# A change to a kernel

A Trainium2 kernel in Tile for eight cores. Each change is traced through the code before it is run; then its result is given, and at the end why.

## The inputs

From the reference program:

~~~python
D_MODEL = 1024
BATCH = 1
SEQ = 1024
DEPTH = 1
HEAD_DIM = 64
A_HEADS = 8
A_WIDTH = A_HEADS * HEAD_DIM
B_HEADS = 8
B_WIDTH = B_HEADS * HEAD_DIM
B_KV = 2
B_HPG = B_HEADS // B_KV
KV_W = B_KV * HEAD_DIM
N_GATES = B_HEADS * 3
CHUNK = 128
L_CMP = 32
STRIDE_CMP = 16
CMP_HIDDEN = 256
L_SEL = 64
N_SEL = 16
WIN = 512
Q_BLOCK = 128
ROPE_THETA = 10000.0
N_GROUPS = 4
EXPERTS_PER_GROUP = 4
N_EXPERTS = N_GROUPS * EXPERTS_PER_GROUP
TOP_K_IN_GROUP = 2
D_FF_EXPERT = 512
D_PLE = 256
EPS = 1e-6
NEG = -1e30
FORCE = 1e6
OFF_Q = 2 * A_WIDTH
OFF_KV = OFF_Q + B_WIDTH
OFF_GATE = OFF_KV + 6 * KV_W
D_IN = OFF_GATE + N_GATES
kernel_name = 'hymba_gmlp_nsa_hiermoe_ple'
~~~

The reference program's inputs, by name, type and shape, before any split over the cores:

~~~text
x: bfloat16 [1, 1024, 1024]
p: bfloat16 [1, 1, 1024, 256]
norm_mix: bfloat16 [1, 1024]
w_in: bfloat16 [1, 1024, 2328]
gmlp_v_norm: bfloat16 [1, 512]
gmlp_w_s: bfloat16 [1, 8, 128, 128]
gmlp_b_s: bfloat16 [1, 8, 128]
cmp_pe_k: bfloat16 [1, 32, 64]
cmp_w1_k: bfloat16 [1, 2048, 256]
cmp_w2_k: bfloat16 [1, 256, 64]
cmp_pe_v: bfloat16 [1, 32, 64]
cmp_w1_v: bfloat16 [1, 2048, 256]
cmp_w2_v: bfloat16 [1, 256, 64]
out_norm_a: bfloat16 [1, 512]
out_norm_b: bfloat16 [1, 512]
w_o: bfloat16 [1, 1024, 1024]
norm_moe: bfloat16 [1, 1024]
router_group: bfloat16 [1, 1024, 4]
router_expert: bfloat16 [1, 1024, 16]
moe_w_gate: bfloat16 [1, 16, 1024, 512]
moe_w_up: bfloat16 [1, 16, 1024, 512]
moe_w_down: bfloat16 [1, 16, 512, 1024]
norm_ple: bfloat16 [1, 1024]
w_ple_proj: bfloat16 [1, 256, 1024]
w_ple_gate: bfloat16 [1, 1024, 1024]
norm_final: bfloat16 [1024]
~~~

## The kernel

This version passes the check below. Parts that the changes do not touch are left out, as marked.

~~~python
import numpy as np
import ml_dtypes
import concourse.bass as bass
from concourse import mybir
F32 = mybir.dt.float32
F16 = mybir.dt.float16
BF = mybir.dt.bfloat16
ACT = mybir.ActivationFunctionType
ALU = mybir.AluOpType
AX = mybir.AxisListType
# ... lines 11 to 16 stand in the diff
        "p": (None, None, c8, None),
        "gmlp_v_norm": (None, c8),
        "gmlp_w_s": (None, c8, None, None),
        "gmlp_b_s": (None, c8, None),
        "moe_w_gate": (None, None, None, c8),
        "moe_w_up": (None, None, None, c8),
        "moe_w_down": (None, None, c8, None),
    }
def _consts():
    P = 128
    ident = np.eye(P, dtype=np.float32)
    f16 = {}
    f16["ident"] = ident
    A = np.zeros((P, 64), np.float32)
    B = np.zeros((P, 64), np.float32)
    for m in range(64):
        A[m, m] = 1.0
        if m < 32:
            B[m + 32, m] = -1.0
        else:
            B[m - 32, m] = 1.0
    A2 = np.roll(A, 64, axis=0)
    B2 = np.roll(B, 64, axis=0)
    f16["qA"], f16["qB"] = A * 0.125, B * 0.125
    f16["kcA"], f16["kcB"] = np.concatenate([A2, A2], 1), np.concatenate([B2, B2], 1)
    f16["ksA"], f16["ksB"] = A, B
    f16["kwA"], f16["kwB"] = A2, B2
    inv = 1.0 / (10000.0 ** (np.arange(32, dtype=np.float64) / 32.0))
    ang = np.arange(1024, dtype=np.float64)[None, :] * inv[np.arange(P) % 32][:, None]
    f16["cos"], f16["sin"] = np.cos(ang), np.sin(ang)
    bf = {}
    bf["ident"] = ident
    q = np.arange(P)[:, None]
    k = np.arange(P)[None, :]
    bf["maskC"] = np.where(k <= q, 0.0, NEGV)
    bf["maskW"] = np.where(k > q, 0.0, NEGV)
    t = np.arange(1024)
    end = np.arange(63) * 16 + 31
    mc = np.where(end[None, :] <= t[:, None], 0.0, NEGV)
    mcp = np.full((1024, 64), NEGV)
    mcp[:, :63] = mc
    bf["maskP"] = mcp.reshape(8, P, 64).transpose(1, 0, 2).reshape(P, 512)
    mt = np.zeros((P, 1024))
# ... lines 60 to 85 stand in the diff
        sb = es.enter_context(tc.sbuf_pool(name="sb", bufs=1))
        wk = es.enter_context(tc.sbuf_pool(name="wk", bufs=2))
        ps = es.enter_context(tc.psum_pool(name="ps", bufs=1))
        def psA(dt=F32, shape=(128, 1024)):
            return ps.tile(list(shape), dt, tag="A", name="psA", bufs=2)
        def psB(dt=F32, shape=(128, 512)):
            return ps.tile(list(shape), dt, tag="B", name="psB", bufs=4)
        mh = sb.tile([128, 128], F32, name="mh")
        nc.gpsimd.memset(mh[:], -0.5)
        def rstd(dst, src):
            nc.vector.tensor_scalar_add(dst, src, EPS)
            nc.gpsimd.tensor_tensor(dst, dst, mh[:, 0:dst.shape[1]], ALU.pow)
        x_sb = sb.tile([128, 8, 1024], BF, name="x_sb", tag="s0")
        w_in = ins["w_in"][0].rearrange("(k p) c -> p k c", p=128)
        wFr = sb.tile([128, 8, 384], BF, name="wFr", tag="a")
        wTr = sb.tile([128, 8, 195], BF, name="wTr", tag="c")
# ... lines 102 to 108 stand in the diff
        def kb(n, rows=128):
            o, w = obf[n]
            return KB[0:rows, o:o + w]
        xr = ins["x"][0].rearrange("(n p) d -> p n d", p=128)
        nc.sync.dma_start(out=x_sb[:, 0:2], in_=xr[:, 0:2])
        nc.sync.dma_start(out=K16[:], in_=d16[:, :])
        nc.sync.dma_start(out=gmix[:], in_=ins["norm_mix"][0].rearrange("(k p) -> p k", p=128))
        def wslice(dst, off, n):
            nc.sync.dma_start(out=dst, in_=w_in[:, :, bass.ds(off, n)])
        wslice(wFr[:, :, 0:64], pid * 64 + 1024, 64)
        wslice(wFr[:, :, 64:128], kvo + 1536, 64)
        wslice(wFr[:, :, 128:192], kvo + 1536 + 2 * 128, 64)
        wslice(wFr[:, :, 192:256], kvo + 1536 + 4 * 128, 64)
        wslice(wFr[:, :, 256:320], pid * 64, 64)
        wslice(wFr[:, :, 320:384], kvo + 1536 + 128, 64)
        wslice(wTr[:, :, 0:64], pid * 64 + 512, 64)
        wslice(wTr[:, :, 64:128], kvo + 1536 + 3 * 128, 64)
        wslice(wTr[:, :, 128:192], kvo + 1536 + 5 * 128, 64)
        wslice(wTr[:, :, 192:195], pid * 3 + 2304, 3)
# ... lines 128 to 134 stand in the diff
        nc.sync.dma_start(out=bsr[:], in_=ins["gmlp_b_s"][0])
        gvb = sb.tile([128, 64], BF, name="gvb")
        nc.sync.dma_start(out=gvb[:], in_=ins["gmlp_v_norm"][0:1, :].to_broadcast([128, 64]))
        w1t = sb.tile([128, 2, 16, 256], BF, name="w1t", tag="s3")
        w1 = {"k": w1t[:, 0], "v": w1t[:, 1]}
        w2 = {}
        peT = {}
        for kv in "kv":
            t = sb.tile([16, 128], BF, name="pe" + kv)
            nc.sync.dma_start(out=t[:], in_=ins["cmp_pe_" + kv][0].rearrange("(l two) d -> l (two d)", two=2))
            peT[kv] = t
            nc.sync.dma_start(out=w1[kv], in_=ins["cmp_w1_" + kv][0].rearrange("(l p) h -> p l h", p=128))
# ... lines 147 to 149 left out
        nc.sync.dma_start(out=xown[:], in_=ins["x"][0, bass.ds(pid * 128, 128), :])
        wor = sb.tile([128, 8, 1024], BF, name="wor", tag="s2")
        nc.sync.dma_start(out=wor[0:64], in_=ins["w_o"][0, 0:512, :].rearrange("(h d) c -> d h c", d=64))
        nc.sync.dma_start(out=wor[64:128], in_=ins["w_o"][0, 512:1024, :].rearrange("(h d) c -> d h c", d=64))
        gcat = sb.tile([128, 8], BF, name="gcat")
        with nc.allow_non_contiguous_dma("gain layout"):
            nc.sync.dma_start(out=gcat[0:64], in_=ins["out_norm_a"][0].rearrange("(h d) -> d h", d=64))
            nc.sync.dma_start(out=gcat[64:128], in_=ins["out_norm_b"][0].rearrange("(h d) -> d h", d=64))
        gmoe = sb.tile([128, 8], BF, name="gmoe")
        nc.sync.dma_start(out=gmoe[:], in_=ins["norm_moe"][0].rearrange("(p k) -> p k", k=8))
        gple = sb.tile([128, 8], BF, name="gple")
        nc.sync.dma_start(out=gple[:], in_=ins["norm_ple"][0].rearrange("(p k) -> p k", k=8))
        rr = sb.tile([128, 8, 20], BF, name="rr")
        nc.sync.dma_start(out=rr[:, :, 0:4], in_=ins["router_group"][0].rearrange("(p k) e -> p k e", k=8))
        nc.sync.dma_start(out=rr[:, :, 4:20], in_=ins["router_expert"][0].rearrange("(p k) e -> p k e", k=8))
        wF = sb.tile([128, 8, 384], F16, name="wF", tag="b")
        wT = sb.tile([128, 8, 195], F16, name="wT", tag="d")
        gm32 = sb.tile([128, 8], F32, name="gm32")
# ... lines 168 to 174 stand in the diff
        for n in range(8):
            junk = wk.tile([128, 1024], BF, name="junk")
            nc.scalar.activation(junk[:], x_sb[:, n], ACT.Square, scale=1.0 / 32.0, accum_out=ssx[:, n:n + 1])
            rstd(rsx[:, n:n + 1], ssx[:, n:n + 1])
            xn = wk.tile([128, 1024], F16, name="xn")
            nc.vector.tensor_scalar_mul(xn[:], x_sb[:, n], rsx[:, n:n + 1])
            pt = psB(F16, (128, 8, 128))
            for k in range(8):
                nc.tensor.transpose(pt[:, k], xn[:, k * 128:(k + 1) * 128], k16("ident"))
            nc.any.tensor_copy(xT[:, :, n * 128:(n + 1) * 128], pt[:])
        qs = sb.tile([64, 1024], F16, name="qs", tag="g")
        kcS = sb.tile([128, 1056], F16, name="kcS", tag="e")
        vcS = sb.tile([128, 1056], F16, name="vcS", tag="f")
        ks = sb.tile([64, 1024], F16, name="ks", tag="h")
        kw = sb.tile([64, 1024], F16, name="kw", tag="i")
        uT = sb.tile([64, 1024], F16, name="uT")
        for S in (kcS, vcS):
            nc.vector.memset(S[64:128, 1023:1024], 0.0)
        cos, sin = k16("cos"), k16("sin")
        def projF(u, half):
            pz = psB()
            for k in range(8):
                nc.tensor.matmul(pz[:], lhsT=wF[:, k, u * 128:(u + 1) * 128],
                                 rhs=xT[:, k, half * 512:(half + 1) * 512], start=(k == 0), stop=(k == 7))
            return pz
        def rot(pz, half):
            sl = slice(half * 512, (half + 1) * 512)
            t1 = wk.tile([128, 512], F16, name="t1")
            t2 = wk.tile([128, 512], F16, name="t2")
            nc.vector.tensor_mul(t1[:], pz[:], cos[:, sl])
            nc.vector.tensor_mul(t2[:], pz[:], sin[:, sl])
            return t1, t2
        def rmm(name, t1, t2):
            A, B = k16(name + "A"), k16(name + "B")
            M = A.shape[1]
            pr = psB()
# ... lines 211 to 213 left out
        def shifted(S, half, pr):
            lo = half * 512
            nc.scalar.copy(S[0:64, lo:lo + 512], pr[0:64])
            if half == 0:
                nc.scalar.copy(S[64:128, 0:511], pr[64:128, 1:512])
            else:
                nc.scalar.copy(S[64:128, 511:1023], pr[64:128])
        for half in range(2):
            sl = slice(half * 512, (half + 1) * 512)
            pz = projF(0, half)
            t1, t2 = rot(pz, half)
# ... lines 225 to 227 left out
            shifted(kcS, half, pr)
            pz = projF(1, half)
            t1, t2 = rot(pz, half)
            pr = rmm("ks", t1, t2)
            nc.scalar.copy(ks[:, sl], pr[0:64])
            pr = rmm("kw", t1, t2)
            nc.scalar.copy(kw[:, sl], pr[0:64])
            pz = projF(2, half)
            nc.scalar.activation(uT[:, sl], pz[0:64], ACT.Gelu_apprx_tanh)
            lo = half * 512
            nc.vector.tensor_copy(vcS[0:64, sl], pz[64:128])
            if half == 0:
                nc.vector.tensor_copy(vcS[64:128, 0:511], pz[64:128, 1:512])
            else:
                nc.vector.tensor_copy(vcS[64:128, 511:1023], pz[64:128])
        vg = sb.tile([128, 8, 64], F32, name="vg")
        va = sb.tile([128, 8, 2, 65], F16, name="va")
        gates = sb.tile([128, 8, 3], F32, name="gates")
        ssv = sb.tile([128, 8], F32, name="ssv")
        nc.vector.memset(va[:, :, :, 64:65], 1.0)
        for n in range(8):
            pz = psB()
            for k in range(8):
                nc.tensor.matmul(pz[:, 0:195], lhsT=xT[:, k, n * 128:(n + 1) * 128], rhs=wT[:, k],
                                 start=(k == 0), stop=(k == 7))
            nc.scalar.activation(vg[:, n], pz[:, 0:64], ACT.Gelu_apprx_tanh)
            nc.scalar.activation(gates[:, n], pz[:, 192:195], ACT.Tanh, scale=0.5)
            nc.vector.tensor_copy(va[:, n, :, 0:64], pz[:, 64:192].rearrange("p (b d) -> p b d", b=2))
            jv = wk.tile([128, 64], F32, name="jv")
            nc.vector.scalar_tensor_tensor(jv[:], vg[:, n], 1.0 / 512.0, vg[:, n], ALU.mult, ALU.mult,
                                           accum_out=ssv[:, n:n + 1])
        nc.vector.tensor_scalar(gates[:], gates[:], 0.5, 0.5, ALU.mult, ALU.add)
        ssall = sb.tile([128, 8, 8], F32, name="ssall")
        with tc.collective(replica_groups=GROUPS, shared_outs=[ssall[:]], sems=1) as cc:
            (recv,) = cc.sems
            cc.remote_dma_broadcast_einops(ssall[:], ssv[:], remote_sem=recv, repeat="R p f -> S p R f")
            cc.wait_inc(recv, 16, acquire=[ssall[:]])
        wgu = sb.tile([128, 2, 16, 8, 64], BF, name="wgu")
        wd = sb.tile([128, 8, 1024], BF, name="wd")
        for e in range(16):
            nc.sync.dma_start(out=wgu[:, 0, e], in_=ins["moe_w_gate"][0, e].rearrange("(p k) f -> p k f", k=8))
            nc.sync.dma_start(out=wgu[:, 1, e], in_=ins["moe_w_up"][0, e].rearrange("(p k) f -> p k f", k=8))
        for e in range(2):
            nc.sync.dma_start(out=wd[64 * e:64 * e + 64], in_=ins["moe_w_down"][0].rearrange("(pr two) f d -> two f pr d", two=2)[e])
        kc = sb.tile([64, 64], F16, name="kc")
        vc = sb.tile([64, 65], F16, name="vc")
        nc.vector.memset(vc[:, 64:65], 1.0)
        for kv, S in (("k", kcS), ("v", vcS)):
            pp = psB(BF, (128, 16))
            nc.tensor.transpose(pp[:], peT[kv][:], kb("ident", 16)[:, 0:16])
            nc.vector.tensor_copy(S[:, 1024:1056:2], pp[:])
            g = sb.tile([128, 2, 63], F16, name="gc" + kv)
            for hh in range(2):
                ph = psB(F32, (128, 65))
                for l in range(16):
                    nc.tensor.matmul(ph[:], lhsT=w1[kv][:, l, hh * 128:(hh + 1) * 128],
                                     rhs=S[:, 2 * l:2 * l + 1025:16], start=(l == 0), stop=(l == 15))
                bc = wk.tile([128, 1], F32, name="bc")
                nc.vector.tensor_copy(bc[:], ph[:, 64:65])
                nc.scalar.activation(g[:, hh], ph[:, 0:63], ACT.Gelu_apprx_tanh, bias=bc[:])
            po = psB(F32, (64, 64))
            if kv == "k":
                for hh in range(2):
                    nc.tensor.matmul(po[:, 0:63], lhsT=w2[kv][:, hh], rhs=g[:, hh], start=(hh == 0), stop=(hh == 1))
                nc.vector.tensor_copy(kc[:, 0:63], po[:, 0:63])
            else:
                for hh in range(2):
                    nc.tensor.matmul(po[0:63], lhsT=g[:, hh], rhs=w2[kv][:, hh], start=(hh == 0), stop=(hh == 1))
                nc.vector.tensor_copy(vc[0:63, 0:64], po[0:63])
        catT = sb.tile([128, 1024], F16, name="catT")
        pw = psB(BF, (128, 128))
        nc.tensor.transpose(pw[:], wsr[:], kb("ident"))
        wsT = sb.tile([128, 128], BF, name="wsT")
        nc.vector.tensor_mul(wsT[:], pw[:], kb("trilT"))
        rsv = sb.tile([128, 8], F32, name="rsv")
        nc.vector.reduce_sum(rsv[:], ssall[:].rearrange("p r n -> p n r"), axis=AX.X)
        rstd(rsv[:], rsv[:])
        vn = sb.tile([128, 8, 64], F16, name="vn")
        for n in range(8):
            nc.vector.scalar_tensor_tensor(vn[:, n], vg[:, n], rsv[:, n:n + 1], gvb[:], ALU.mult, ALU.mult)
        for half in range(2):
            pm = psB(F32, (64, 512))
# ... lines 310 to 316 stand in the diff
            qi = qs[:, i * 128:(i + 1) * 128]
            nm = wk.tile([128, 3], F32, name="nm")
            nm16 = wk.tile([128, 3], F16, name="nm16")
            j0 = max(0, i - 4)
            blocks = {0: list(range(0, i + 1)), 1: list(range(j0, i + 1))}
            for b, K in ((0, ks), (1, kw)):
                js = blocks[b]
                S = psA()
                c = 0
                w = len(js) * 128
                while c < w:
# ... lines 328 to 330 left out
                    nc.tensor.matmul(S[:, c:c + cw], lhsT=qi, rhs=K[:, js[0] * 128 + c:js[0] * 128 + c + cw],
                                     start=True, stop=not (has_diag or has_far))
                    if has_far:
                        nc.tensor.matmul(S[:, 0:128], lhsT=kb("ident"), rhs=kb("maskW"), start=False,
                                         stop=not has_diag)
                    if has_diag:
                        nc.tensor.matmul(S[:, w - 128:w], lhsT=kb("ident"), rhs=kb("maskC"), start=False, stop=True)
                    c += cw
                nc.vector.tensor_reduce(nm[:, b:b + 1], S[:, 0:w], AX.X, ALU.max, negate=True)
            Sc = psB()
            nc.tensor.matmul(Sc[:, 0:63], lhsT=qi, rhs=kc[:, 0:63], start=True, stop=False)
            nc.tensor.matmul(Sc[:, 0:63], lhsT=kb("ident"), rhs=kb("maskP")[:, i * 64:i * 64 + 63], start=False, stop=True)
            nc.vector.tensor_reduce(nm[:, 2:3], Sc[:, 0:63], AX.X, ALU.max, negate=True)
            nc.vector.tensor_scalar_min(nm16[:], nm[:], 60000.0)
            po = psB(F32, (128, 3, 65))
            for b, K in ((0, ks), (1, kw)):
                js = blocks[b]
                nb = nm16[:, b:b + 1].to_broadcast([128, 128])
                PT = wk.tile([128, 8, 128], F16, name="PT")
                for c in range(0, len(js), 4):
                    part = js[c:c + 4]
                    ST = psB()
                    for a, j in enumerate(part):
                        o = ST[:, a * 128:(a + 1) * 128]
                        masked = j == i or (b == 1 and j == i - 4)
                        nc.tensor.matmul(o, lhsT=K[:, j * 128:(j + 1) * 128], rhs=qi, start=True, stop=False)
                        nc.tensor.matmul(o, lhsT=nb, rhs=k16("ident"), start=False, stop=not masked)
                        if masked:
                            nc.tensor.matmul(o, lhsT=kb("maskC" if j == i else "maskW"), rhs=kb("ident"),
                                             start=False, stop=True)
                    nc.scalar.activation(PT[:, c:c + len(part)], ST[:, 0:len(part) * 128].rearrange("p (a q) -> p a q", q=128), ACT.Exp)
                for a, j in enumerate(js):
                    nc.tensor.matmul(po[:, b], lhsT=PT[:, a], rhs=va[:, j, b], start=(a == 0), stop=(a == len(js) - 1))
            STc = psB()
            nc.tensor.matmul(STc[0:63, 0:128], lhsT=kc[:, 0:63], rhs=qi, start=True, stop=False)
            nc.tensor.matmul(STc[0:63, 0:128], lhsT=nm16[:, 2:3].to_broadcast([128, 63]), rhs=k16("ident"), start=False, stop=False)
            nc.tensor.matmul(STc[0:63, 0:128], lhsT=kb("ident", 63)[:, 0:63], rhs=kb("maskPT", 63)[:, i * 128:(i + 1) * 128], start=False, stop=True)
            PTc = wk.tile([64, 128], F16, name="PTc")
            nc.scalar.activation(PTc[0:63], STc[0:63, 0:128], ACT.Exp)
            nc.tensor.matmul(po[:, 2], lhsT=PTc[0:63], rhs=vc[0:63], start=True, stop=True)
            co = wk.tile([128, 3], F32, name="co")
            nc.vector.tensor_scalar_max(co[:], po[:, :, 64], 1e-30)
            nc.vector.reciprocal(co[:], co[:])
            nc.vector.tensor_mul(co[:, 0:2], co[:, 0:2], gates[:, i, 1:3])
            nc.vector.tensor_mul(co[:, 2:3], co[:, 2:3], gates[:, i, 0:1])
            oa_ = wk.tile([128, 64], F32, name="oa_")
            oq = wk.tile([128, 64], F16, name="oq")
            nc.vector.tensor_scalar_mul(oa_[:], po[:, 0, 0:64], co[:, 0:1])
            nc.vector.scalar_tensor_tensor(oa_[:], po[:, 1, 0:64], co[:, 1:2], oa_[:], ALU.mult, ALU.add)
            nc.vector.scalar_tensor_tensor(oq[:], po[:, 2, 0:64], co[:, 2:3], oa_[:], ALU.mult, ALU.add)
            pt = psB(F16, (128, 128))
            nc.tensor.transpose(pt[64:128], oq[:], k16("ident"))
            nc.scalar.copy(catT[64:128, i * 128:(i + 1) * 128], pt[64:128])
        wpg = sb.tile([128, 8, 1024], BF, name="wpg", tag="s3")
        nc.sync.dma_start(out=wpg[:], in_=ins["w_ple_gate"][0].rearrange("(p k) c -> p k c", k=8))
        wpp = sb.tile([128, 2, 1024], BF, name="wpp")
        nc.sync.dma_start(out=wpp[:], in_=ins["w_ple_proj"][0].rearrange("(a p) c -> p a c", p=128))
        pown = sb.tile([128, 256], BF, name="pown")
        nc.sync.dma_start(out=pown[:], in_=ins["p"][0, 0])
        gfb = sb.tile([128, 1024], BF, name="gfb", tag="i")
        nc.sync.dma_start(out=gfb[:], in_=ins["norm_final"][None, :].to_broadcast([128, 1024]))
        rc = sb.tile([128, 8, 128], F16, name="rc")
        with tc.collective(replica_groups=GROUPS, shared_outs=[rc[:]], sems=1) as cc:
            (recv,) = cc.sems
            cc.remote_dma_broadcast_einops(rc[:], catT[:].rearrange("p (s t) -> p s t", s=8), remote_sem=recv,
                                           rearrange="R p S f -> S p R f")
# ... lines 397 to 419 stand in the diff
            ss = sb.tile([128, 1], F32, name="ss" + nm_)
            rs = sb.tile([128, 1], F32, name="rs" + nm_)
            junk = wk.tile([128, 1024], BF, name="junk")
            nc.scalar.activation(junk[:], src, ACT.Square, scale=1.0 / 32.0, accum_out=ss[:])
            rstd(rs[:], ss[:])
            return rs
        rs1 = norm_rstd(h32[:], "h")
        hn = sb.tile([128, 1024], F32, name="hn", tag="f0")
        nc.vector.tensor_scalar_mul(hn[:], h32[:], rs1[:])
        hnT32 = sb.tile([128, 8, 128], F32, name="hnT32", tag="f1")
        gmo32 = sb.tile([128, 8], F32, name="gmo32")
# ... lines 431 to 445 stand in the diff
        pL = psB(F32, (128, 20))
        for k in range(8):
            nc.tensor.matmul(pL[:], lhsT=hnT32[:, k], rhs=rr32[:, k], start=(k == 0), stop=(k == 7))
        lg = sb.tile([128, 20], F32, name="lg")
        nc.vector.tensor_copy(lg[:], pL[:])
        gm = sb.tile([128, 1], F32, name="gm")
        nc.vector.tensor_reduce(gm[:], lg[:, 0:4], AX.X, ALU.max)
        ngm = sb.tile([128, 1], F32, name="ngm")
        nc.vector.tensor_scalar_mul(ngm[:], gm[:], -1.0)
# ... lines 455 to 462 stand in the diff
        m8 = sb.tile([128, 8], F32, name="m8")
        lmf = lm[:].rearrange("p a b -> p (a b)")
        nc.vector.max(m8[:], lmf)
        nm1 = sb.tile([128, 1], F32, name="nm1")
        nc.vector.tensor_scalar_mul(nm1[:], m8[:, 0:1], -1.0)
        ee = sb.tile([128, 16], F32, name="ee")
        nc.scalar.activation(ee[:], lmf, ACT.Exp, bias=nm1[:])
        cm = sb.tile([128, 16], F32, name="cm")
        s2 = sb.tile([128, 1], F32, name="s2")
# ... lines 472 to 511 stand in the diff
            nc.tensor.transpose(pq[:, a], pown[:, a * 128:(a + 1) * 128], kb("ident"))
        pTt = sb.tile([128, 2, 128], BF, name="pTt")
        nc.vector.tensor_copy(pTt[:], pq[:])
        pp = psA()
        for half in range(2):
            for a in range(2):
                nc.tensor.matmul(pp[:, half * 512:(half + 1) * 512], lhsT=pTt[:, a], rhs=wpp[:, a, half * 512:(half + 1) * 512],
                                 start=(a == 0), stop=(a == 1))
# ... lines 520 to 528 stand in the diff
        rs2 = norm_rstd(h2[:], "p")
        hp = sb.tile([128, 1024], BF, name="hp", tag="c")
        nc.vector.tensor_scalar_mul(hp[:], h2[:], rs2[:])
        pT2 = psB(BF, (128, 8, 128))
        for k in range(8):
            nc.tensor.transpose(pT2[:, k], hp[:, k::8], kb("ident"))
        hpT = sb.tile([128, 8, 128], BF, name="hpT", tag="d")
        gpl32 = sb.tile([128, 8], F32, name="gpl32")
        nc.vector.tensor_copy(gpl32[:], gple[:])
        nc.vector.tensor_mul(hpT[:], pT2[:], gpl32[:, :, None].to_broadcast([128, 8, 128]))
        pg = psA()
        for half in range(2):
            for k in range(8):
                nc.tensor.matmul(pg[:, half * 512:(half + 1) * 512], lhsT=hpT[:, k], rhs=wpg[:, k, half * 512:(half + 1) * 512],
# ... lines 543 to 549 left out
        nc.vector.scalar_tensor_tensor(fo[:], h2[:], rs3[:], gfb[:], ALU.mult, ALU.mult)
        fA = sb.tile([128, 8, 1024], BF, name="fA", tag="s0")
        with tc.collective(replica_groups=GROUPS, shared_outs=[fA[:]], sems=1) as cc:
            (recv,) = cc.sems
            cc.remote_dma_broadcast_einops(fA[:], fo[:], remote_sem=recv, repeat="R p f -> S p R f")
            cc.wait_inc(recv, 16, acquire=[fA[:]])
        nc.sync.dma_start(out=outs[0][0].rearrange("(n p) d -> p n d", p=128), in_=fA[:])
~~~

## The check

Each version is built for the chip and then run in the instruction-level simulator with its race detector on. The run must end, and the outputs must be finite and agree with the reference within bounds. A version can fail by a data race, a semaphore race, a deadlock, NaN or inf, wrong values, a read of memory that it has not written, or a refusal by the build. The simulator fills memory that was never written with NaN and refuses most reads of bytes that still belong to an earlier tile. Tile gives a tile its slot at its first write; tiles of one tag take their slots in the order in which the code first writes them, while other ready work may be reordered; a deadlock over slots is found when the kernel is built.

## Change 1, to the kernel above

~~~diff
--- before.py
+++ after.py
@@ -11,6 +11,7 @@
 GROUPS = [list(range(8))]
 EPS = 1e-6
 NEGV = -1e30
+NT = 11
 def input_shard_spec():
     c8 = ("core_a", "core_b", "hbm")
     return {
@@ -60,26 +61,37 @@
     mt[:63] = mc.T
     bf["maskPT"] = mt
     bf["trilT"] = (q <= k).astype(np.float32)
-    blk = np.zeros((P, P))
-    blk[:64, :64] = 1.0 / 512
-    blk[64:, 64:] = 1.0 / 512
+    blk = np.zeros((P, 2))
+    blk[:64, 0] = 1.0 / 512
+    blk[64:, 1] = 1.0 / 512
     bf["blk"] = blk
-    bf["ones"] = np.ones((P, 64))
+    bf["ones"] = np.ones((P, P))
+    bf["U"] = (q < k).astype(np.float32)
+    f16["iota"] = np.broadcast_to(np.arange(P), (P, P))
+    f16["iota16"] = np.broadcast_to(np.arange(P) % 16, (P, P))
+    f16["E"] = (q % 16 == k % 16).astype(np.float32)
+    f16["E2"] = (q // 16 == np.arange(8)[None, :]).astype(np.float32)
+    f32 = {}
+    f32["ident"] = ident
+    f32["tok"] = np.arange(8)[None, :] * 128 + q
+    f32["m128"] = np.broadcast_to(np.arange(8) * 128, (P, 8))
+    f32["iota11"] = np.broadcast_to(np.arange(NT), (P, NT))
+    f32["one"] = np.ones((P, 4))
     def pack(d, dt):
         off, cols = {}, 0
         for n, a in d.items():
             off[n] = (cols, a.shape[1])
             cols += a.shape[1]
         return np.ascontiguousarray(np.concatenate(list(d.values()), 1).astype(dt)), off
-    return pack(f16, np.float16), pack(bf, ml_dtypes.bfloat16)
+    return pack(f16, np.float16), pack(bf, ml_dtypes.bfloat16), pack(f32, np.float32)
 def kernel(tc, ins, outs):
     nc = tc.nc
-    (c16, o16), (cbf, obf) = _consts()
+    (c16, o16), (cbf, obf), (c32, o32) = _consts()
     pid = nc.partition_id()
     kvo = nc.s_assert_within(pid >> 2, 0, 1) * 64
     d16 = nc.inline_tensor(c16, name="const16")
     dbf = nc.inline_tensor(cbf, name="constbf")
-    did = nc.inline_tensor(np.eye(128, dtype=np.float32), name="const32")
+    did = nc.inline_tensor(c32, name="const32")
     import contextlib
     es = contextlib.ExitStack()
     with es:
@@ -102,7 +114,10 @@
         gmix = sb.tile([128, 8], BF, name="gmix")
         K16 = sb.tile([128, c16.shape[1]], F16, name="K16")
         KB = sb.tile([128, cbf.shape[1]], BF, name="KB")
-        id32 = sb.tile([128, 128], F32, name="id32")
+        K32 = sb.tile([128, c32.shape[1]], F32, name="K32")
+        def k32(n):
+            o, w = o32[n]
+            return K32[:, o:o + w]
         def k16(n, rows=128):
             o, w = o16[n]
             return K16[0:rows, o:o + w]
@@ -128,7 +143,7 @@
         for i in range(1, 4):
             nc.sync.dma_start(out=x_sb[:, 2 * i:2 * i + 2], in_=xr[:, 2 * i:2 * i + 2])
         nc.sync.dma_start(out=KB[:], in_=dbf[:, :])
-        nc.sync.dma_start(out=id32[:], in_=did[:, :])
+        nc.sync.dma_start(out=K32[:], in_=did[:, :])
         wsr = sb.tile([128, 128], BF, name="wsr")
         nc.sync.dma_start(out=wsr[:], in_=ins["gmlp_w_s"][0, 0])
         bsr = sb.tile([1, 128], BF, name="bsr")
@@ -168,7 +183,7 @@
         nc.vector.tensor_copy(gm32[:], gmix[:])
         for k in range(8):
             nc.vector.tensor_scalar_mul(wF[:, k], wFr[:, k], gm32[:, k:k + 1])
-            nc.gpsimd.tensor_scalar_mul(wT[:, k], wTr[:, k], gm32[:, k:k + 1])
+            nc.vector.tensor_scalar_mul(wT[:, k], wTr[:, k], gm32[:, k:k + 1])
         xT = sb.tile([128, 8, 1024], F16, name="xT", tag="s1")
         ssx = sb.tile([128, 8], F32, name="ssx")
         rsx = sb.tile([128, 8], F32, name="rsx")
@@ -310,7 +325,7 @@
             for j in range(4):
                 n = half * 4 + j
                 nc.tensor.matmul(pm[:, j * 128:(j + 1) * 128], lhsT=vn[:, n], rhs=wsT[:], start=True, stop=False)
-                nc.tensor.matmul(pm[:, j * 128:(j + 1) * 128], lhsT=kb("ones", 1), rhs=bsr[:], start=False, stop=True)
+                nc.tensor.matmul(pm[:, j * 128:(j + 1) * 128], lhsT=kb("ones", 1)[:, 0:64], rhs=bsr[:], start=False, stop=True)
             sl = slice(half * 512, (half + 1) * 512)
             nc.vector.tensor_mul(catT[0:64, sl], pm[:], uT[:, sl])
         for i in range(8):
@@ -397,23 +412,25 @@
             cc.wait_inc(recv, 16, acquire=[rc[:]])
         gc32 = sb.tile([128, 8], F32, name="gc32")
         nc.vector.tensor_copy(gc32[:], gcat[:])
-        wo = sb.tile([128, 8, 1024], F16, name="wo", tag="s1")
-        for h in range(8):
-            nc.gpsimd.tensor_scalar_mul(wo[:, h], wor[:, h], gc32[:, h:h + 1])
         sq = sb.tile([128, 8, 128], BF, name="sq", tag="e")
         nc.vector.tensor_mul(sq[:], rc[:], rc[:])
-        pss = psB(F32, (128, 128))
+        pss = psB(F32, (128, 2))
         for h in range(8):
-            nc.tensor.matmul(pss[:], lhsT=kb("blk"), rhs=sq[:, h], start=(h == 0), stop=(h == 7))
-        rsc = sb.tile([128, 128], F32, name="rsc")
-        rstd(rsc[:], pss[:])
+            nc.tensor.matmul(pss[:], lhsT=sq[:, h], rhs=kb("blk"), start=(h == 0), stop=(h == 7))
+        rc2 = sb.tile([128, 2], F32, name="rc2")
+        rstd(rc2[:], pss[:])
+        rc16 = sb.tile([128, 2, 64], F16, name="rc16")
+        nc.vector.tensor_copy(rc16[:], rc2[:, :, None].to_broadcast([128, 2, 64]))
+        prb = psB(F32, (128, 128))
+        nc.tensor.matmul(prb[:], lhsT=rc16[:].rearrange("p a b -> p (a b)"), rhs=k16("ident"), start=True, stop=True)
         catn = sb.tile([128, 8, 128], F16, name="catn", tag="f")
-        nc.vector.tensor_mul(catn[:], rc[:], rsc[:, None, :].to_broadcast([128, 8, 128]))
+        for h in range(8):
+            nc.vector.scalar_tensor_tensor(catn[:, h], rc[:, h], gc32[:, h:h + 1], prb[:], ALU.mult, ALU.mult)
         pH = psA()
         for half in range(2):
             for h in range(8):
                 nc.tensor.matmul(pH[:, half * 512:(half + 1) * 512], lhsT=catn[:, h],
-                                 rhs=wo[:, h, half * 512:(half + 1) * 512], start=(h == 0), stop=(h == 7))
+                                 rhs=wor[:, h, half * 512:(half + 1) * 512], start=(h == 0), stop=(h == 7))
         h32 = sb.tile([128, 1024], F32, name="h32", tag="b")
         nc.vector.tensor_add(h32[:], pH[:], xown[:])
         def norm_rstd(src, nm_):
@@ -431,15 +448,15 @@
         nc.vector.tensor_copy(gmo32[:], gmoe[:])
         pT = psA(F32, (128, 8, 128))
         for k in range(8):
-            nc.tensor.transpose(pT[:, k], hn[:, k::8], id32[:])
+            nc.tensor.transpose(pT[:, k], hn[:, k::8], k32("ident"))
         nc.vector.tensor_mul(hnT32[:], pT[:], gmo32[:, :, None].to_broadcast([128, 8, 128]))
-        hnTb = sb.tile([128, 8, 128], BF, name="hnTb", tag="g")
-        nc.vector.tensor_copy(hnTb[:], hnT32[:])
-        hnA = sb.tile([128, 8, 8, 128], BF, name="hnA", tag="s0")
+        hnTb = sb.tile([128, 128, 8], BF, name="hnTb", tag="g")
+        nc.vector.tensor_copy(hnTb[:].rearrange("p t k -> p k t"), hnT32[:])
+        hnA = sb.tile([128, 1024, 8], BF, name="hnA", tag="s0")
         with tc.collective(replica_groups=GROUPS, shared_outs=[hnA[:]], sems=1) as cc:
             (recv,) = cc.sems
-            cc.remote_dma_broadcast_einops(hnA[:].rearrange("p r k t -> p r (k t)"), hnTb[:].rearrange("p k t -> p (k t)"), remote_sem=recv,
-                                           repeat="R p f -> S p R f")
+            cc.remote_dma_broadcast_einops(hnA[:].rearrange("p (r t) k -> p r (t k)", r=8), hnTb[:].rearrange("p t k -> p (t k)"),
+                                           remote_sem=recv, repeat="R p f -> S p R f")
             cc.wait_inc(recv, 16, acquire=[hnA[:]])
         rr32 = sb.tile([128, 8, 20], F32, name="rr32")
         nc.vector.tensor_copy(rr32[:], rr[:])
@@ -455,8 +472,14 @@
         eg = sb.tile([128, 4], F32, name="eg")
         sg_ = sb.tile([128, 1], F32, name="sg_")
         nc.scalar.activation(eg[:], lg[:, 0:4], ACT.Exp, bias=ngm[:], accum_out=sg_[:])
+        rt = sb.tile([128, 8], F32, name="rt")
+        ge = sb.tile([128, 4], F32, name="ge")
+        nc.vector.tensor_scalar(ge[:], lg[:, 0:4], gm[:], None, ALU.is_ge)
+        gs = sb.tile([128, 4], F32, name="gs")
+        nc.vector.tensor_tensor_scan(gs[:], k32("one"), ge[:], 0.0, ALU.mult, ALU.add)
+        nc.vector.scalar_tensor_tensor(rt[:, 0:4], gs[:], 1.5, ge[:], ALU.is_lt, ALU.mult)
         pen = sb.tile([128, 4], F32, name="pen")
-        nc.vector.tensor_scalar(pen[:], lg[:, 0:4], gm[:], -1e30, ALU.is_lt, ALU.mult)
+        nc.vector.tensor_scalar(pen[:], rt[:, 0:4], 1.0, 1e30, ALU.subtract, ALU.mult)
         lm = sb.tile([128, 4, 4], F32, name="lm")
         nc.vector.tensor_tensor(lm[:], lg[:, 4:20].rearrange("p (a b) -> p a b", a=4),
                                 pen[:, :, None].to_broadcast([128, 4, 4]), ALU.add)
@@ -472,40 +495,118 @@
         nc.vector.scalar_tensor_tensor(cm[:], lmf, m8[:, 1:2], ee[:], ALU.is_ge, ALU.mult, accum_out=s2[:])
         nc.vector.tensor_mul(s2[:], s2[:], sg_[:])
         nc.vector.reciprocal(s2[:], s2[:])
-        nc.vector.tensor_scalar_mul(cm[:], cm[:], s2[:])
-        cmA = sb.tile([128, 8, 16], F32, name="cmA")
-        with tc.collective(replica_groups=GROUPS, shared_outs=[cmA[:]], sems=1) as cc:
+        c4 = sb.tile([128, 4], F32, name="c4")
+        nc.vector.reduce_sum(c4[:], cm[:].rearrange("p (a b) -> p b a", a=4), axis=AX.X)
+        nc.vector.tensor_scalar_mul(rt[:, 4:8], c4[:], s2[:])
+        rtA = sb.tile([128, 8, 8], F32, name="rtA")
+        with tc.collective(replica_groups=GROUPS, shared_outs=[rtA[:]], sems=1) as cc:
             (recv,) = cc.sems
-            cc.remote_dma_broadcast_einops(cmA[:], cm[:], remote_sem=recv, repeat="R p f -> S p R f")
-            cc.wait_inc(recv, 16, acquire=[cmA[:]])
-        yA = sb.tile([128, 8, 1024], BF, name="yA", tag="s1")
+            cc.remote_dma_broadcast_einops(rtA[:], rt[:], remote_sem=recv, repeat="R p f -> S p R f")
+            cc.wait_inc(recv, 16, acquire=[rtA[:]])
+        I32 = mybir.dt.int32
+        U16 = mybir.dt.uint16
+        M9 = sb.tile([128, 9, 4], BF, name="M9")
+        nc.vector.memset(M9[:, 8], 0.0)
+        nc.vector.tensor_copy(M9[:, 0:8], rtA[:, :, 0:4])
+        pR = psB(F32, (128, 9, 4))
+        nc.tensor.matmul(pR[:], lhsT=kb("U"), rhs=M9[:], start=True, stop=False)
         for r in range(8):
-            py = psA()
-            for g in range(4):
-                p1 = psB(F32, (128, 2, 4, 64))
-                for k in range(8):
-                    nc.tensor.matmul(p1[:], lhsT=hnA[:, r, k], rhs=wgu[:, :, 4 * g:4 * g + 4, k, :], start=(k == 0), stop=(k == 7))
-                sg = wk.tile([128, 4, 64], F32, name="sg")
-                nc.scalar.activation(sg[:], p1[:, 0], ACT.Silu)
-                nc.vector.tensor_mul(sg[:], sg[:], cmA[:, r, 4 * g:4 * g + 4, None].to_broadcast([128, 4, 64]))
-                hd = wk.tile([128, 4, 64], BF, name="hd")
-                nc.vector.tensor_mul(hd[:], p1[:, 1], sg[:])
-                pt = psB(BF, (128, 2, 128))
-                hdf = hd[:].rearrange("p a b -> p (a b)")
+            nc.tensor.matmul(pR[:, r + 1:9], lhsT=kb("ones"), rhs=M9[:, r:r + 1].to_broadcast([128, 8 - r, 4]),
+                             start=False, stop=(r == 7))
+        cmp = sb.tile([128, 4, 8], F32, name="cmp")
+        nc.vector.tensor_tensor(cmp[:], pR[:, 8, :, None].to_broadcast([128, 4, 8]),
+                                k32("m128")[:, None, :].to_broadcast([128, 4, 8]), ALU.is_gt)
+        nt = sb.tile([128, 4], F32, name="nt")
+        nc.vector.reduce_sum(nt[:], cmp[:], axis=AX.X)
+        cs = sb.tile([128, 4], F32, name="cs")
+        nc.vector.tensor_tensor_scan(cs[:], k32("one"), nt[:], 0.0, ALU.mult, ALU.add)
+        gcmp = sb.tile([128, NT, 3], F32, name="gcmp")
+        nc.vector.tensor_tensor(gcmp[:], k32("iota11")[:, :, None].to_broadcast([128, NT, 3]),
+                                cs[:, None, 0:3].to_broadcast([128, NT, 3]), ALU.is_ge)
+        gj = sb.tile([128, NT], F32, name="gj")
+        nc.vector.reduce_sum(gj[:], gcmp[:], axis=AX.X)
+        gji = sb.tile([128, NT], I32, name="gji")
+        nc.vector.tensor_copy(gji[:], gj[:])
+        base = sb.tile([128, 4], F32, name="base")
+        nc.vector.tensor_sub(base[:], cs[:], nt[:])
+        sl4 = sb.tile([128, 8, 4], F32, name="sl4")
+        nc.vector.scalar_tensor_tensor(sl4[:], base[:, None, :].to_broadcast([128, 8, 4]), 128.0, pR[:, 0:8], ALU.mult, ALU.add)
+        nc.vector.tensor_mul(sl4[:], sl4[:], rtA[:, :, 0:4])
+        slot = sb.tile([128, 8], F32, name="slot")
+        nc.vector.reduce_sum(slot[:], sl4[:], axis=AX.X)
+        si = sb.tile([128, 8], I32, name="si")
+        nc.vector.tensor_copy(si[:], slot[:])
+        sp = sb.tile([128, 4, 8], I32, name="sp")
+        nc.vector.tensor_single_scalar(sp[:, 0], si[:], 15, ALU.bitwise_and)
+        nc.vector.tensor_single_scalar(sp[:, 1], si[:], 4, ALU.arith_shift_right)
+        nc.vector.tensor_single_scalar(sp[:, 2], si[:], 127, ALU.bitwise_and)
+        nc.vector.tensor_single_scalar(sp[:, 3], si[:], 7, ALU.arith_shift_right)
+        sf = sb.tile([128, 4, 8], F32, name="sf")
+        nc.vector.tensor_copy(sf[:], sp[:])
+        Aw = sb.tile([128, 8, 128], F16, name="Aw")
+        Cw = sb.tile([128, 8, 88], F16, name="Cw")
+        Ap = sb.tile([128, 8, 128], F16, name="Ap")
+        pI = psB(F32, (128, 88))
+        for r in range(8):
+            nc.vector.tensor_scalar(Aw[:, r], k16("iota16"), sf[:, 0, r:r + 1], None, ALU.is_equal)
+            nc.vector.tensor_scalar(Cw[:, r], k16("iota")[:, 0:88], sf[:, 1, r:r + 1], k32("tok")[:, r:r + 1], ALU.is_equal, ALU.mult)
+            nc.tensor.matmul(pI[:], lhsT=Aw[:, r], rhs=Cw[:, r], start=(r == 0), stop=(r == 7))
+        idx = sb.tile([128, 88], U16, name="idx")
+        nc.vector.tensor_scalar_mul(idx[:], pI[:], 4.0)
+        J = sb.tile([128, 8, NT], F16, name="J")
+        nc.vector.tensor_tensor(J[:], k32("iota11")[:, None, :].to_broadcast([128, 8, NT]),
+                                sf[:, 3, :, None].to_broadcast([128, 8, NT]), ALU.is_equal)
+        Cp = sb.tile([128, 8, NT, 4], F16, name="Cp")
+        nc.vector.tensor_tensor(Cp[:], J[:, :, :, None].to_broadcast([128, 8, NT, 4]),
+                                rtA[:, :, None, 4:8].to_broadcast([128, 8, NT, 4]), ALU.mult)
+        pC = psB(F32, (128, NT, 4))
+        for r in range(8):
+            nc.vector.tensor_scalar(Ap[:, r], k16("iota"), sf[:, 2, r:r + 1], None, ALU.is_equal)
+            nc.tensor.matmul(pC[:], lhsT=Ap[:, r], rhs=Cp[:, r], start=(r == 0), stop=(r == 7))
+        cS = sb.tile([128, NT, 4], F32, name="cS")
+        nc.vector.tensor_copy(cS[:], pC[:])
+        S8 = sb.tile([128, 8, 8], F16, name="S8")
+        nc.vector.tensor_tensor(S8[:], k16("E2")[:, None, :].to_broadcast([128, 8, 8]), slot[:, :, None].to_broadcast([128, 8, 8]), ALU.mult)
+        pU = psB(F32, (128, 64))
+        nc.tensor.matmul(pU[:], lhsT=k16("E"), rhs=S8[:], start=True, stop=True)
+        idxU = sb.tile([128, 64], U16, name="idxU")
+        nc.vector.tensor_scalar_mul(idxU[:], pU[:], 4.0)
+        yT = sb.tile([128, NT * 128, 8], BF, name="yT")
+        hnV = hnA[:].rearrange("p t k -> p (t k)").bitcast(F32).rearrange("p (t k) -> p t k", k=4)
+        for j in range(NT):
+            gr = nc.tensor.value_load(gji[0:1, j:j + 1], min_val=0, max_val=3)
+            xg = wk.tile([128, 128, 8], BF, name="xg", bufs=3)
+            nc.gpsimd.indirect_copy(xg[:].rearrange("p t k -> p (t k)").bitcast(F32).rearrange("p (t k) -> p t k", k=4), hnV,
+                                    idx[:, 8 * j:8 * j + 8], True)
+            p1 = psB(F32, (128, 2, 4, 64))
+            for k in range(8):
+                nc.tensor.matmul(p1[:], lhsT=xg[:, :, k], rhs=wgu[:, :, bass.ds(gr * 4, 4), k, :], start=(k == 0), stop=(k == 7))
+            sg = wk.tile([128, 4, 64], F32, name="sg")
+            nc.scalar.activation(sg[:], p1[:, 0], ACT.Silu)
+            nc.vector.tensor_mul(sg[:], sg[:], cS[:, j, :, None].to_broadcast([128, 4, 64]))
+            hd = wk.tile([128, 4, 64], BF, name="hd")
+            nc.vector.tensor_mul(hd[:], p1[:, 1], sg[:])
+            pt = psB(BF, (128, 2, 128))
+            hdf = hd[:].rearrange("p a b -> p (a b)")
+            for a in range(2):
+                nc.tensor.transpose(pt[:, a], hdf[:, a * 128:(a + 1) * 128], kb("ident"))
+            hT = wk.tile([128, 2, 128], BF, name="hT")
+            nc.any.tensor_copy(hT[:], pt[:])
+            py = psA(F32, (128, 8, 128))
+            for kk in range(8):
                 for a in range(2):
-                    nc.tensor.transpose(pt[:, a], hdf[:, a * 128:(a + 1) * 128], kb("ident"))
-                hT = wk.tile([128, 2, 128], BF, name="hT")
-                nc.any.tensor_copy(hT[:], pt[:])
-                for a in range(2):
-                    for half in range(2):
-                        nc.tensor.matmul(py[:, half * 512:(half + 1) * 512], lhsT=hT[:, a],
-                                         rhs=wd[:, 2 * g + a, half * 512:(half + 1) * 512],
-                                         start=(g == 0 and a == 0), stop=(g == 3 and a == 1))
-            nc.any.tensor_copy(yA[:, r], py[:])
-        yr = sb.tile([128, 8, 1024], BF, name="yr", tag="s2")
+                    nc.tensor.matmul(py[:, kk], lhsT=wd[:, bass.ds(gr * 2 + a, 1), kk * 128:(kk + 1) * 128].rearrange("p a b -> p (a b)"), rhs=hT[:, a],
+                                     start=(a == 0), stop=(a == 1))
+            nc.any.tensor_copy(yT[:, j * 128:(j + 1) * 128].rearrange("p t k -> p k t"), py[:])
+        yA = sb.tile([128, 8, 128, 8], BF, name="yA", tag="s1")
+        yV = yT[:].rearrange("p t k -> p (t k)").bitcast(F32).rearrange("p (t k) -> p t k", k=4)
+        for r in range(8):
+            nc.gpsimd.indirect_copy(yA[:, r].rearrange("p t k -> p (t k)").bitcast(F32).rearrange("p (t k) -> p t k", k=4), yV,
+                                    idxU[:, 8 * r:8 * r + 8], True)
+        yr = sb.tile([128, 8, 128, 8], BF, name="yr", tag="s2")
         with tc.collective(replica_groups=GROUPS, shared_outs=[yr[:]], sems=1) as cc:
             (recv,) = cc.sems
-            cc.remote_dma_broadcast_einops(yr[:], yA[:], remote_sem=recv, rearrange="R p S f -> S p R f")
+            cc.remote_dma_broadcast_einops(yr[:].rearrange("p r t k -> p r (t k)"), yA[:].rearrange("p r t k -> p r (t k)"), remote_sem=recv, rearrange="R p S f -> S p R f")
             cc.wait_inc(recv, 16, acquire=[yr[:]])
         pq = psB(BF, (128, 2, 128))
         for a in range(2):
@@ -520,9 +621,9 @@
         ppj = sb.tile([128, 1024], F32, name="ppj", tag="a")
         nc.any.tensor_copy(ppj[:], pp[:])
         py = psA()
-        for half in range(2):
+        for kk in range(8):
             for r in range(8):
-                nc.tensor.matmul(py[:, half * 512:(half + 1) * 512], lhsT=kb("ident"), rhs=yr[:, r, half * 512:(half + 1) * 512],
+                nc.tensor.matmul(py[:, kk * 128:(kk + 1) * 128], lhsT=yr[:, r, :, kk], rhs=kb("ident"),
                                  start=(r == 0), stop=(r == 7))
         h2 = sb.tile([128, 1024], F32, name="h2", tag="f1")
         nc.vector.tensor_add(h2[:], py[:], h32[:])
~~~

### Trace

1. Hunks in order.
- NT = 11 and the constants: `blk` shrinks to 2 columns, `ones` grows to 128, `U` is added; `iota`, `iota16`, `E`, `E2` join K16; `id32` becomes `K32` with 159 columns.
- `wT` scaling moves from Pool to Vector.
- `ones` is sliced to 64 columns for the bias matmul.
- `wo` goes, the gain moves into `catn`, and `pss` is turned round, with `rc2`, `rc16`, `prb`.
- `hnTb` and `hnA` become token-major.
- The group mask is made one-hot by a scan; `rt`/`rtA` replace `cmA`.
- A routing block builds `idx`, `idxU`, `cS`; 11 expert tiles run with a register `gr`; `yT`, `yA`, `yr` are token-major.
- The final sum becomes 64 transposing matmuls.

2. Norm of the concatenation. `pss` with lhsT=sq[:, h] (feature by token) and rhs=blk gives token by 2. `rstd(rc2[:], pss[:])` reads PSUM on Vector and runs the power on `rc2` in SBUF on Pool, so Pool sees no PSUM. `mh[:, 0:2]` matches. `rc16` is token by 128, and multiplying by the identity gives feature by token in `prb`. `catn` then takes one PSUM tensor input, `prb`, and one pointer scalar. `wor` is bf16 against fp16 `catn`; the passing kernel already mixes an fp16 `qi` group with bf16 masks, but only in separate matmuls. A lhsT fp16 with rhs bf16 in one matmul is new here. The scores use fp16 with fp16 and `kb` with `kb`; however `lhsT=vn` (fp16) with `rhs=wsT` (BF) stands in the passing gMLP matmul, so the combination is exercised.

3. Does the one-hot hold? The scan state is 1*state + ge, so `gs` counts maxima. `(gs < 1.5) * ge` leaves the first one. `pen` is (1-1)*1e30 = 0 or -1e30. The other groups' exponentials are 0, and `c4` sums over the groups for each expert, giving four weights. `s2` is the reciprocal of sum times `sg_`, as before.

4. Prefix counts. `lhsT=kb("U")` gives out[m] = sum over q<m, over all 36 columns, the ninth block zero through the memset. At r=0 the ones matmul adds to 1:9 (8 blocks), at r=4 to 5:9 (4 blocks), at r=7 to 8:9 (1 block), with stop there. All columns were written by the starting matmul, so bits are set and every later one adds. `pR[:, 8]` is the group total.

5. Tile counts. `cmp` counts thresholds 0, 128, ..., 896 below the total, which is the ceiling of n/128. At most 8 + 3 = 11 tiles arise, equal to NT. Slots reach at most 1407, so `slot>>4` is at most 87, inside 88, and `slot>>7` at most 10. fp16 holds 1407 exactly. `gj` counts cs[0..2] at or below j, so it lies in 0..3 for empty trailing tiles too.

6. Index tables. `pI[m, s]` is the token in slot 16s + m%16. At j=0 columns 0:8 give 128 slots, at j=5 columns 40:48, at j=10 columns 80:88. Empty slots hold 0, a written token, and `cS` is 0 there. `idxU` uses `E` and `E2`: partition m, column 8r+c is the slot of token r*128 + 16c + m%16, the same wrapping. The factor 4 matches four F32 words per token, top values 4092 and 5628. The Trainium skill does not say how this gather counts its indices, so that stays a residual risk.

7. Expert tiles. `xg[:, :, k]` is 128 tokens at step 8; the rhs is 2 by 4 by 64 = 512 columns, one bank. `wd` pair gr*2+a matches `hdf` chunk a, two experts of 64 rows. `py[:, kk]` puts features on partitions; each kk group closes (a=0, a=1) before the next start in its bank, so cleared bits harm nothing. `yT` is written whole over j=0..10 before the second gather. The last sum has lhsT = yr[:, r, :, kk] (feature by token) and the identity, giving token by features kk*128.., groups again sequential.

8. Slots. `psA` has 2 by 2 banks and `psB` 4 banks, 8 in all. `pR` is allocated from tag B and read last by `sl4`, before `pI`, `pC`, `pU` need more than the four. `prb` likewise drains into `catn`. No cycle of slots appears.

9. Space in SBUF. Does `yT = sb.tile([128, NT * 128, 8], BF, name="yT")` fit? It carries no tag, so it takes its own slot of 1408*8*2 = 22528 bytes. Printed `sb` tags, per partition:
- s0, s1, s2, s3: 4 * 16384 = 65536.
- `wgu` 32768 and `wd` 16384: running total 114688.
- `yT`: 137216.
- a and b, 6144 each: 149504. c and d, 3120 each: 155744.
- K16 3208*2 = 6416, KB 2306*2 = 4612, K32 636: 167408.
- g, h, i, `uT` 8192: 175600. e and f 4224: 179824.
- `vg`, `catT`, `rc`, `xown` 8192 and `va` 2080: 190096.
- `wpp`, f0, f1 12288: 202384.
- `Aw` 2048, `Cw` 1408, `Ap` 2048: 207888.
- `vn` 1024, `mh`, `pown`, `pTt`, the two `pe` and two `gc` tiles about 2560: about 211470.

10. The `wk` pool, two buffers each: `junk` 4096, `xn` 4096, `t1` 2048, `t2` 2048, `PT` 4096, `sg` 2048, `hd` 1024, `hT` 1024, `jv` 512, `oa_` 512, `oq` 256; `xg` with bufs=3 is 3*2048 = 6144. That is 27904, taking the total to about 239400 before the small statistics tiles. The Trainium skill's SBUF page gives 224 KiB active per partition, 229376 bytes, of which about 208 KiB (212992) is usable after the descriptor scratch. The sum exceeds both, by about 10 KB and 26 KB.

11. Is the sum consistent with the earlier version passing? Removing `yT`, `xg`, `Aw`, `Cw`, `Ap` and about 2 KB of new constants and `rc16` leaves about 202 to 204 thousand bytes with small tiles, under 212992. The removed `wo` frees nothing, since tag s1 keeps its 16384 for `xT` and `yA`; dropping `rsc` and `cmA` returns only 1024. Lines left out can only add tiles, not take any away.

12. Weighing. The routing arithmetic closes at each place traced. The gather's index convention is the main unknown on the data side, met only if the build succeeds. The space overflow comes at build time, independent of schedule, and is large against the uncertainty of the sum. The forecast is that the build refuses the kernel for lack of SBUF space, the untagged `yT` with `xg` tipping it over.

Verdict before the run: the build refuses it (chance of passing: 9 in 100).

### Result

The version was refused by the build.

~~~text
ValueError: Not enough space for pool "sb" with 213.78125 kb per partition, max_allocated=0 in MemoryType.SB. There was 207.8740234375 kb per partition left
Pool allocated at kernel.py:109
~~~

## Trying a fix

Steps 9, 10 and 12 found it. The message's 213.78125 kb is pool `sb` alone, against 207.8740234375 kb left; `wk`, 28 KB by its printed tiles, comes on top. About 34 KB must go, so dead slots take `yT`, `Aw`, `Cw`, `Ap`, `xg` and others.

~~~diff
--- before.py
+++ after.py
@@ -192,5 +192,5 @@
             nc.scalar.activation(junk[:], x_sb[:, n], ACT.Square, scale=1.0 / 32.0, accum_out=ssx[:, n:n + 1])
             rstd(rsx[:, n:n + 1], ssx[:, n:n + 1])
-            xn = wk.tile([128, 1024], F16, name="xn")
+            xn = wk.tile([128, 1024], F16, name="xn", tag="xn")
             nc.vector.tensor_scalar_mul(xn[:], x_sb[:, n], rsx[:, n:n + 1])
             pt = psB(F16, (128, 8, 128))
@@ -203,5 +203,5 @@
         ks = sb.tile([64, 1024], F16, name="ks", tag="h")
         kw = sb.tile([64, 1024], F16, name="kw", tag="i")
-        uT = sb.tile([64, 1024], F16, name="uT")
+        uT = sb.tile([64, 1024], F16, name="uT", tag="a")
         for S in (kcS, vcS):
             nc.vector.memset(S[64:128, 1023:1024], 0.0)
@@ -215,6 +215,6 @@
         def rot(pz, half):
             sl = slice(half * 512, (half + 1) * 512)
-            t1 = wk.tile([128, 512], F16, name="t1")
-            t2 = wk.tile([128, 512], F16, name="t2")
+            t1 = wk.tile([128, 512], F16, name="t1", tag="t1")
+            t2 = wk.tile([128, 512], F16, name="t2", tag="t2")
             nc.vector.tensor_mul(t1[:], pz[:], cos[:, sl])
             nc.vector.tensor_mul(t2[:], pz[:], sin[:, sl])
@@ -256,5 +256,5 @@
             else:
                 nc.vector.tensor_copy(vcS[64:128, 511:1023], pz[64:128])
-        vg = sb.tile([128, 8, 64], F32, name="vg")
+        vg = sb.tile([128, 8, 64], F32, name="vg", tag="c")
         va = sb.tile([128, 8, 2, 65], F16, name="va")
         gates = sb.tile([128, 8, 3], F32, name="gates")
@@ -362,5 +362,5 @@
                 js = blocks[b]
                 nb = nm16[:, b:b + 1].to_broadcast([128, 128])
-                PT = wk.tile([128, 8, 128], F16, name="PT")
+                PT = wk.tile([128, 8, 128], F16, name="PT", tag="xn")
                 for c in range(0, len(js), 4):
                     part = js[c:c + 4]
@@ -544,7 +544,7 @@
         sf = sb.tile([128, 4, 8], F32, name="sf")
         nc.vector.tensor_copy(sf[:], sp[:])
-        Aw = sb.tile([128, 8, 128], F16, name="Aw")
-        Cw = sb.tile([128, 8, 88], F16, name="Cw")
-        Ap = sb.tile([128, 8, 128], F16, name="Ap")
+        Aw = sb.tile([128, 8, 128], F16, name="Aw", tag="e")
+        Cw = sb.tile([128, 8, 88], F16, name="Cw", tag="c")
+        Ap = sb.tile([128, 8, 128], F16, name="Ap", tag="f")
         pI = psB(F32, (128, 88))
         for r in range(8):
@@ -572,9 +572,9 @@
         idxU = sb.tile([128, 64], U16, name="idxU")
         nc.vector.tensor_scalar_mul(idxU[:], pU[:], 4.0)
-        yT = sb.tile([128, NT * 128, 8], BF, name="yT")
+        yT = sb.tile([128, NT * 128, 8], BF, name="yT", tag="s2")
         hnV = hnA[:].rearrange("p t k -> p (t k)").bitcast(F32).rearrange("p (t k) -> p t k", k=4)
         for j in range(NT):
             gr = nc.tensor.value_load(gji[0:1, j:j + 1], min_val=0, max_val=3)
-            xg = wk.tile([128, 128, 8], BF, name="xg", bufs=3)
+            xg = wk.tile([128, 128, 8], BF, name="xg", tag="xn")
             nc.gpsimd.indirect_copy(xg[:].rearrange("p t k -> p (t k)").bitcast(F32).rearrange("p (t k) -> p t k", k=4), hnV,
                                     idx[:, 8 * j:8 * j + 8], True)
@@ -582,8 +582,8 @@
             for k in range(8):
                 nc.tensor.matmul(p1[:], lhsT=xg[:, :, k], rhs=wgu[:, :, bass.ds(gr * 4, 4), k, :], start=(k == 0), stop=(k == 7))
-            sg = wk.tile([128, 4, 64], F32, name="sg")
+            sg = wk.tile([128, 4, 64], F32, name="sg", tag="t1")
             nc.scalar.activation(sg[:], p1[:, 0], ACT.Silu)
             nc.vector.tensor_mul(sg[:], sg[:], cS[:, j, :, None].to_broadcast([128, 4, 64]))
-            hd = wk.tile([128, 4, 64], BF, name="hd")
+            hd = wk.tile([128, 4, 64], BF, name="hd", tag="t2")
             nc.vector.tensor_mul(hd[:], p1[:, 1], sg[:])
             pt = psB(BF, (128, 2, 128))
~~~

`sb` loses 16384 bytes through `yT` in s2, 5504 through `Aw`, `Cw`, `Ap` and 4096 through `uT`, `vg`; `wk` loses 13312. That is 39296 against about 34700 needed. Each shared slot passes from a tile read for the last time to a later one, so no cycle of slots is seen. The gathers' index convention and the register-offset matmuls have not yet been run and remain the main risk. Chance of passing: 66 in 100.

The patched version passed the check.

The run confirms that `sb` and `wk` now fit together and that the outputs agree, though the patched version was not run on a chip. Sharing slots cures the fault for the check. It gives up the third buffer of `xg`, which now takes turns on two, and `yr`, now behind `yT` on `s2`, cannot take the peers' writes before this core's last gather out of `yT`. No hunk was tested alone.

## Why change 1 failed

The deciding rule is Tile's slot rule: tiles of one tag share slots as large as the largest tile on it, while a tag of its own costs slots of its own, one per buffer, for as long as its pool is open, here the whole kernel. The limit of about 208 KiB is on the Trainium skill's SBUF page. Before the change, expert output went straight into `yA` on `s1`, with no `yT`, `xg` or one-hot tables.

On a chip. The build refuses this version, so no program exists and nothing reaches a chip.

The trace in hindsight. The forecast was right. Steps 9 and 10 decided it, with untagged `yT` and `xg`.

Step 9's "about 211470" adds up for what it lists, but the reported pool is 218,912 bytes, some 7,400 more: small tiles, padding and perhaps left-out lines. So `sb` overflows alone, where the trace needed `wk` too.

Step 11 is false at "about 2 KB of new constants" and `rc16`: 784 + 132 + 124 + 256 = 1,296 bytes. Its "202 to 204 thousand bytes with small tiles" is likely several thousand low for the same omission.

Step 10's 27904 adds up for what it lists, but it leaves out the printed `PTc`, 2·256 = 512 bytes, which is not a statistics tile.

Step 2's "is new here" is false, as its own `vn` and `wsT` example shows.

The patched version keeps the index factor 4, which settles step 6's doubt in the simulator.

To carry over. When a change adds tiles on tags of their own and SBUF is nearly full, sum the slots of all SBUF pools that are open together per partition, every buffer and small tile included, against about 208 KiB. Credit a deleted tile only with the bytes by which it exceeds the largest tile left on its tag, once for each of the tag's buffers.
